# A change to a kernel

A Trainium2 kernel in Tile. Each change is traced through the code before it is run; then its result is given, and at the end why.

## The inputs

From the reference program:

~~~python
D_MODEL = 2048
BATCH = 1
SEQ = 512
DEPTH = 1
N_MIXERS = 2
GRID_W = 64
N_HEADS = 16
HEAD_DIM = D_MODEL // N_HEADS
WIN_H_MAX = 8
WIN_W = 16
CONV_WIDTH = 31
D_FF = 4 * D_MODEL
N_CONV_LAYERS = (DEPTH + N_MIXERS - 1) // N_MIXERS
N_NA_LAYERS = DEPTH // N_MIXERS
NORM_EPS = 1e-5
kernel_name = "hybrid_conformer_natten_encoder"
_drawn_inputs = setup_inputs
def setup_inputs(seed: int = 0) -> dict:
    key = jax.random.key(seed)
    ks = jax.random.split(key, 24)
    def nrm(k, shape, scale):
        return jax.random.normal(k, shape, jnp.float32) * scale
    d = D_MODEL
    return {
        "x": nrm(ks[0], (BATCH, SEQ, d), 1.0),
        "norm_mix_g": 1.0 + nrm(ks[1], (DEPTH, d), 0.02),
        "norm_ffn_g": 1.0 + nrm(ks[2], (DEPTH, d), 0.02),
        "final_norm_g": 1.0 + nrm(ks[3], (d,), 0.02),
        "conv_w_pw1": nrm(ks[4], (N_CONV_LAYERS, d, 2 * d), d ** -0.5),
        "conv_b_pw1": nrm(ks[5], (N_CONV_LAYERS, 2 * d), 0.02),
        "conv_w_dw": nrm(ks[6], (N_CONV_LAYERS, CONV_WIDTH, d), CONV_WIDTH ** -0.5),
        "conv_b_dw": nrm(ks[7], (N_CONV_LAYERS, d), 0.02),
        "conv_ln_g": 1.0 + nrm(ks[8], (N_CONV_LAYERS, d), 0.02),
        "conv_ln_b": nrm(ks[9], (N_CONV_LAYERS, d), 0.02),
        "conv_w_pw2": nrm(ks[10], (N_CONV_LAYERS, d, d), d ** -0.5),
        "conv_b_pw2": nrm(ks[11], (N_CONV_LAYERS, d), 0.02),
        "na_w_qkv": nrm(ks[12], (N_NA_LAYERS, d, 3 * d), d ** -0.5),
        "na_b_qkv": nrm(ks[13], (N_NA_LAYERS, 3 * d), 0.02),
        "na_rpb": nrm(ks[14], (N_NA_LAYERS, N_HEADS, 2 * WIN_H_MAX - 1, 2 * WIN_W - 1), 0.1),
        "na_w_o": nrm(ks[15], (N_NA_LAYERS, d, d), d ** -0.5),
        "na_b_o": nrm(ks[16], (N_NA_LAYERS, d), 0.02),
        "ffn_w_up": nrm(ks[17], (DEPTH, d, D_FF), d ** -0.5),
        "ffn_w_down": nrm(ks[18], (DEPTH, D_FF, d), D_FF ** -0.5),
    }
def setup_inputs(seed=0):
    import zlib
    import numpy as np
    out = dict(_drawn_inputs(seed))
    spreads = {}
    factors = {'norm_mix_g': 4.394,
     'norm_ffn_g': 3.32,
     'final_norm_g': 8.683,
     'conv_b_pw1': 4.394,
     'conv_ln_g': 4.199,
     'conv_ln_b': 4.88,
     'conv_b_pw2': 3.203,
     'conv_b_dw': 7.13}
    for name, (base, spread) in spreads.items():
        noise = np.random.default_rng([zlib.crc32(name.encode()), seed]).standard_normal(out[name].shape)
        drawn = base * np.exp(spread * noise) if base else spread * noise
        out[name] = __import__('jax').numpy.asarray(drawn.astype(out[name].dtype))
    for name, factor in factors.items():
        out[name] = (out[name] * factor).astype(out[name].dtype)
    return out
~~~

## The kernel

This version passes the check below.

~~~python
from contextlib import ExitStack
import concourse.bass as bass
import concourse.tile as tile
from concourse import mybir
from concourse.masks import make_identity
from concourse._compat import with_exitstack
F32 = mybir.dt.float32
F32R = mybir.dt.float32r
AF = mybir.ActivationFunctionType
ALU = mybir.AluOpType
PSUM = bass.MemoryType.PSUM
P = 128
T = 512
D = 2048
DFF = 8192
NK = D // P
CW = 31
HALF = CW // 2
UW = T + CW - 1
EPS = 1e-5
C_GMIX, C_GFFN, C_GFIN, C_BA, C_BG, C_BDW, C_LNG, C_LNB, C_BPW2 = (16 * i for i in range(9))
HT = T // 2
EDGE = HT + 16
POOL_TAPS = [5, 6] * 7 + [9]
LAST_POOL, LAST_PE = (8, 9), (7, 8)
PE_TAPS = max(LAST_PE)
PRE = 2
SQ_ENG = "AAPAAPAAPAAPAAPA"
SHIFT_FROM = 4
WARM = 12
X_AT = (1, 2, 4)
PE_AT = (2, 4)
SPLIT_AT = (1, 4)
TAIL = (20, 6, 4, 2, 3)
LN_AT = ((0, 2, 1), (0, 3, 0), (0, 3, 2))
FF_CHUNK = 1024
FIN_POOL = (3, 7)
@with_exitstack
def conformer_layer(ctx: ExitStack, tc: tile.TileContext, xT, vecs, wdw, w1, w2, wup, wdn, outT):
    nc = tc.nc
    const = ctx.enter_context(tc.tile_pool(name="const", bufs=1))
    acts = ctx.enter_context(tc.tile_pool(name="acts", bufs=1))
    wpool = ctx.enter_context(tc.tile_pool(name="wpool", bufs=4))
    pp = ctx.enter_context(tc.tile_pool(name="pp", bufs=1, space=PSUM))
    ctx.enter_context(tc.manual_schedule(engines={mybir.EngineType.PE}))
    vec = const.tile([P, 144], F32, name="vec")
    wd = const.tile([P, NK, CW], F32, name="wd")
    ones = const.tile([P, P], F32, name="ones")
    nc.vector.memset(ones, 1.0)
    ident = const.tile([P, P], F32, name="ident")
    make_identity(nc, ident)
    tiny = const.tile([P, 1], F32, name="tiny")
    nc.scalar.activation(out=tiny, in_=ones[:, 0:1], func=AF.Sigmoid)
    invd = const.tile([P, 2], F32, name="invd")
    nc.vector.memset(invd[:, 0:1], 1.0 / D)
    nc.vector.memset(invd[:, 1:2], -1.0 / D)
    nmean = const.tile([P, P], F32, name="nmean")
    nc.vector.memset(nmean, -1.0 / P)
    mhalf = const.tile([P, 4], F32, name="mhalf")
    nc.vector.memset(mhalf, -0.5)
    def col(base, k):
        return vec[:, base + k : base + k + 1]
    pieces = []
    w1v = w1.rearrange("(k p) (s c) -> p s k c", p=P, s=2)
    for j in range(NK):
        for k in range(0, NK, 4):
            pieces.append((w1v[:, :, k : k + 4, j * P : (j + 1) * P], [P, 2, 4, P]))
    n_p1 = len(pieces)
    def wide(w, r0, c0):
        pieces.append((w[r0 : r0 + 2 * P, c0 : c0 + 512].rearrange("(k p) c -> p k c", p=P), [P, 2, 512]))
    for g in range(4):
        for k in range(0, NK, 2):
            wide(w2, k * P, g * 512)
    for c in range(DFF // FF_CHUNK):
        for g in range(FF_CHUNK // 512):
            for k in range(0, NK, 2):
                wide(wup, k * P, c * FF_CHUNK + g * 512)
        for g in range(4):
            for k in range(0, FF_CHUNK // P, 2):
                wide(wdn, c * FF_CHUNK + k * P, g * 512)
    raws, prepped = {}, {}
    state = {"raw": 0, "prep": 0}
    def fetch(upto):
        while state["raw"] < min(upto, len(pieces)):
            i = state["raw"]
            src, shape = pieces[i]
            r = wpool.tile(shape, F32, tag="wr", name=f"wr{i}")
            if len(shape) == 4:
                for s in range(2):
                    nc.sync.dma_start(out=r[:, s], in_=src[:, s])
            else:
                nc.sync.dma_start(out=r, in_=src)
            raws[i] = r
            state["raw"] += 1
    def split_hi(i):
        shape = pieces[i][1]
        r = raws[i]
        pool, bufs = (ph1, 1) if i == n_p1 else (wpool, 4)
        hi = pool.tile(shape, F32R, tag="wh", name=f"wh{i}", bufs=bufs)
        lo = pool.tile(shape, F32R, tag="wl", name=f"wl{i}", bufs=bufs)
        prepped[i] = (hi, lo)
        nc.scalar.copy(out=hi, in_=r)
    def split_lo(i, eng):
        r = raws.pop(i)
        hi, lo = prepped[i]
        eng.tensor_tensor(out=lo, in0=r, in1=hi.bitcast(F32), op=ALU.subtract)
    def prep(upto):
        fetch(upto + 2)
        while state["prep"] < min(upto, len(pieces)):
            i = state["prep"]
            state["prep"] += 1
            if i:
                split_hi(i)
                split_lo(i, nc.gpsimd if 1 < i < n_p1 else nc.vector)
                continue
            shape = pieces[i][1]
            r = raws.pop(i)
            hi, lo = (wpool.tile(shape, F32R, tag=t, name=f"{t}{i}") for t in ("wh", "wl"))
            for h in range(2):
                nc.scalar.copy(out=hi[:, h], in_=r[:, h])
                nc.vector.tensor_tensor(out=lo[:, h], in0=r[:, h], in1=hi[:, h].bitcast(F32), op=ALU.subtract)
            prepped[i] = (hi, lo)
    def mm3(out, wh, wl, xh, xl, start, stop, **kw):
        nc.tensor.matmul(out, lhsT=wh, rhs=xh, start=start, stop=False, **kw)
        nc.tensor.matmul(out, lhsT=wh, rhs=xl, start=False, stop=False, **kw)
        nc.tensor.matmul(out, lhsT=wl, rhs=xh, start=False, stop=stop, **kw)
    banks_of = {"mm": 4, "x": 3, "y": 1}
    def bank(tag, name):
        return pp.tile([P, T], F32, tag=tag, name=name, bufs=banks_of[tag])
    def diag(r, name, pool):
        n = r.shape[1]
        dg = pool.tile([P, 4, P], F32, tag="diag", name=f"dg_{name}", bufs=2 if pool is ph1 else 1)[:, 0:n]
        nc.vector.tensor_tensor(
            out=dg,
            in0=ident[:, None, :].to_broadcast([P, n, P]),
            in1=r[:, :, None].to_broadcast([P, n, P]),
            op=ALU.mult,
        )
        return dg
    def spread(dg, out, start=True):
        nc.tensor.matmul(
            out, lhsT=ones, rhs=dg.rearrange("p a b -> p (a b)"), start=start, stop=True, skip_group_check=True
        )
        return out
    def colsum(b, c0, parts, t0, n, first, last, neg=0):
        for i, part in enumerate(parts):
            for t in range(n):
                nc.tensor.matmul(
                    b[:, c0 + t : c0 + t + 1],
                    lhsT=part[:, t0 + t * P : t0 + (t + 1) * P],
                    rhs=invd[:, neg : neg + 1],
                    start=first and i == 0 and t == 0,
                    stop=last and i == len(parts) - 1,
                    skip_group_check=True,
                )
    def rms_scale(b, name, pool, n=4):
        ms = pool.tile([P, n], F32, tag=f"ms{n}", name=f"ms_{name}", bufs=2)
        nc.vector.tensor_scalar_add(out=ms, in0=b[:, 0:n], scalar1=EPS)
        r = pool.tile([P, n], F32, tag=f"rr{n}", name=f"rr_{name}", bufs=2)
        nc.gpsimd.tensor_tensor(out=r, in0=ms, in1=mhalf[:, 0:n], op=ALU.pow)
        return diag(r, name, pool)
    p1 = ExitStack()
    ph1 = p1.enter_context(tc.tile_pool(name="ph1", bufs=2, reuse_waits="tile"))
    warm = bank("y", "warm")
    for _ in range(WARM):
        nc.tensor.matmul(warm[:, 0:P], lhsT=ones, rhs=ones, start=True, stop=True)
    xg = [ph1.tile([P, 4, T], F32, tag=f"v{g}", name=f"x{g}", bufs=1) for g in range(4)]
    def load_x(k, n):
        nc.sync.dma_start(
            out=xg[k // 4][:, k % 4 : k % 4 + n, :],
            in_=xT[k * P : (k + n) * P].rearrange("(k p) t -> p k t", p=P),
        )
    nc.scalar.dma_start(out=vec, in_=vecs)
    load_x(0, 1)
    fetch(1)
    load_x(1, 1)
    load_x(2, 2)
    load_x(4, 2)
    fetch(2)
    load_x(6, 2)
    load_x(8, 4)
    fetch(3)
    load_x(12, 4)
    fetch(4)
    nc.sync.dma_start(out=wd, in_=wdw)
    ubuf = [ph1.tile([P, UW], F32, tag=f"u{i}", name=f"u{i}", bufs=1) for i in range(3)]
    for u in ubuf:
        nc.gpsimd.memset(u[:, 0:HALF], 0.0)
        nc.gpsimd.memset(u[:, HALF + T : UW], 0.0)
    def x_of(k):
        return xg[k // 4][:, k % 4, :]
    def split_scaled(pool, tag, name, src, g):
        hi = pool.tile([P, T], F32R, tag=tag[0], name=f"{name}h", bufs=1)
        lo = pool.tile([P, T], F32R, tag=tag[1], name=f"{name}l", bufs=1)
        nc.scalar.activation(out=hi, in_=src, func=AF.Copy, scale=g)
        nc.vector.scalar_tensor_tensor(
            out=lo, in0=src, scalar=g, in1=hi.bitcast(F32), op0=ALU.mult, op1=ALU.subtract
        )
        return hi, lo
    ah, al = [None] * NK, [None] * NK
    ssp = bank("x", "ssx")
    ss = ph1.tile([P, T], F32, tag="S", name="ss", bufs=1)
    for k in range(NK):
        if k % 4 == 2 or k == 0:
            prep(min((k + 2) // 4 + 1, 4))
        ah[k], al[k] = split_scaled(acts, (f"a{2 * k}", f"a{2 * k + 1}"), f"hx{k}", x_of(k), col(C_GMIX, k))
    for k in range(NK):
        sq = ph1.tile([P, T], F32, tag=("sq", "vt", "pc")[k % 3], name=f"sqx{k}")
        eng = SQ_ENG[k]
        if eng == "A":
            nc.scalar.activation(out=sq, in_=x_of(k), func=AF.Square)
        else:
            (nc.gpsimd if eng == "P" else nc.vector).tensor_mul(out=sq, in0=x_of(k), in1=x_of(k))
        if k == 0:
            nc.vector.tensor_copy(out=ssp, in_=sq)
        else:
            nc.vector.tensor_add(out=ss if k == NK - 1 else ssp, in0=sq, in1=ssp)
    def pw1(j, t0=0, n=T, more=False, hooks=None):
        pa, pg = bank("mm", f"pa{j}_{t0}")[:, 0:n], bank("mm", f"pg{j}_{t0}")[:, 0:n]
        for k in range(0, NK, 4):
            i = 4 * j + k // 4
            prep(min(i + 4, n_p1))
            wh, wl = prepped[i] if more else prepped.pop(i)
            for kk in range(4):
                if hooks and k + kk in hooks:
                    hooks[k + kk]()
                xh, xl = ah[k + kk][:, t0 : t0 + n], al[k + kk][:, t0 : t0 + n]
                for s, b in ((0, pa), (1, pg)):
                    mm3(b, wh[:, s, kk], wl[:, s, kk], xh, xl, k + kk == 0, k + kk == NK - 1)
        return pa, pg
    vg = [None] * 4
    box = {}
    def glu(j, pa, pg, t0=0):
        n = pa.shape[1]
        tg = ph1.tile([P, T], F32, tag="tg", name=f"tg{j}_{t0}", bufs=1)[:, 0:n]
        if j < PRE:
            nc.vector.tensor_mul(out=tg, in0=pg, in1=box["rmix"])
            pg = tg
        nc.scalar.activation(out=tg, in_=pg, func=AF.Sigmoid, bias=col(C_BG, j))
        if j < PRE:
            ta = ph1.tile([P, T], F32, tag="ta", name=f"ta{j}", bufs=1)
            nc.vector.tensor_mul(out=ta, in0=pa, in1=box["rmix"])
            pa = ta
        nc.vector.scalar_tensor_tensor(
            out=ubuf[j % 3][:, HALF + t0 : HALF + t0 + n],
            in0=pa,
            scalar=col(C_BA, j),
            in1=tg,
            op0=ALU.add,
            op1=ALU.mult,
        )
    def conv_parts(j, npool, t0=0, n=T, npe=0):
        u = ubuf[j % 3][:, t0 : t0 + n + CW - 1]
        vt = ph1.tile([P, T], F32, tag="vt", name=f"vt{j}_{t0}")[:, 0:n]
        if t0 == 0:
            box["chain"] = [bank("x", f"acc{j}_{i}") for i in range(2)]
        chain = [b[:, t0 : t0 + n] for b in box["chain"]]
        end = CW - npe
        pc = []
        def on_pool(c):
            pm = ph1.tile([P, T], F32, tag="pm", name=f"pm{j}_{t0}_{c}", bufs=3)[:, 0:n]
            if c == 0:
                nc.scalar.activation(
                    out=pm, in_=u[:, 0:n], func=AF.Identity, scale=wd[:, j, 0:1], bias=col(C_BDW, j)
                )
                pc.append(pm)
                return
            nc.scalar.activation(out=pm, in_=u[:, c : c + n], func=AF.Copy, scale=wd[:, j, c : c + 1])
            pn = ph1.tile([P, T], F32, tag="pc", name=f"pc{j}_{t0}_{c}")[:, 0:n]
            nc.gpsimd.tensor_add(out=pn, in0=pc[-1], in1=pm)
            pc.append(pn)
        def on_vector(c):
            acc = chain[(c - npool) % 2]
            src = acc
            if c == npool and j >= SHIFT_FROM:
                src = box["kb"][:, t0 : t0 + n]
            elif c < npool + 2:
                nc.vector.tensor_scalar_mul(out=acc, in0=u[:, c : c + n], scalar1=wd[:, j, c : c + 1])
                return
            nc.vector.scalar_tensor_tensor(
                out=acc if c < end - 1 else vt,
                in0=u[:, c : c + n],
                scalar=wd[:, j, c : c + 1],
                in1=src,
                op0=ALU.mult,
                op1=ALU.add,
            )
        def join():
            nc.vector.tensor_add(out=vt, in0=vt, in1=chain[(end - npool) % 2])
        return on_pool, on_vector, join, vt, pc
    def conv(j, npool):
        on_pool, on_vector, join, vt, pc = conv_parts(j, npool)
        for c in range(npool):
            on_pool(c)
        for c in range(npool, CW):
            on_vector(c)
        join()
        if j % 4 == 0:
            vg[j // 4] = ph1.tile([P, 4, T], F32, tag=f"v{j // 4}", name=f"v{j // 4}", bufs=1)
        nc.gpsimd.tensor_add(out=vg[j // 4][:, j % 4], in0=vt, in1=pc[-1])
    def conv_pe(acce, t0, n, i0, i1, npe):
        u = ubuf[(NK - 1) % 3]
        for i in range(i0, i1):
            c = CW - 1 - i
            nc.tensor.matmul(
                acce[:, t0 : t0 + n],
                lhsT=box["dgw"][:, i],
                rhs=u[:, t0 + c : t0 + c + n],
                start=i == 0,
                stop=i == npe - 1,
                skip_group_check=True,
            )
    def shift():
        box["kb"] = bank("y", "kb")
        nc.tensor.matmul(box["kb"], lhsT=nmean, rhs=vg[0][:, 0, :], start=True, stop=True)
    def sums(j):
        v = vg[j // 4][:, j % 4, :]
        if j < SHIFT_FROM:
            nc.vector.tensor_add(out=v, in0=v, in1=box["kb"])
        sq = ph1.tile([P, T], F32, tag="sq", name=f"sq{j}")
        nc.scalar.activation(out=sq, in_=v, func=AF.Square)
        box[j] = (v, sq)
        if j == NK - 2:
            return
        if j == 0:
            box["S"] = ph1.tile([P, T], F32, tag="S", name="S", bufs=1)
            box["Q"] = ph1.tile([P, T], F32, tag="Q", name="Q", bufs=1)
            nc.gpsimd.tensor_copy(out=box["S"], in_=v)
            nc.gpsimd.tensor_copy(out=box["Q"], in_=sq)
        else:
            nc.gpsimd.tensor_add(out=box["S"], in0=box["S"], in1=v)
            nc.gpsimd.tensor_add(out=box["Q"], in0=box["Q"], in1=sq)
    def x_sum():
        with tc.high_priority():
            b = bank("x", "cs_mix")
            colsum(b, 0, [ss], 0, 4, True, True)
            box["dg"] = rms_scale(b, "mix", ph1)
    def x_scale():
        with tc.high_priority():
            box["rbank"] = spread(box["dg"], bank("x", "sp_mix"))
            box["rmix"] = ph1.tile([P, T], F32, name="rmix", bufs=1)
            nc.scalar.copy(out=box["rmix"], in_=box["rbank"])
    for j in range(NK - 1):
        banks = pw1(j, hooks={X_AT[1]: x_sum, X_AT[2]: x_scale} if j == X_AT[0] else None)
        if j < PRE - 1:
            held = banks
            continue
        if j == PRE - 1:
            xn = ph1.tile([P, 3, T], F32, tag="xn", name="xn", bufs=1)
            for k in range(NK):
                t = xn[:, k % 3, :]
                if k % 2:
                    nc.gpsimd.tensor_mul(out=t, in0=x_of(k), in1=box["rmix"])
                else:
                    nc.vector.tensor_mul(out=t, in0=x_of(k), in1=box["rbank"])
                ah[k], al[k] = split_scaled(acts, (f"a{2 * k}", f"a{2 * k + 1}"), f"hn{k}", t, col(C_GMIX, k))
            if PRE == 2:
                glu(0, *held)
        glu(j, *banks)
        if j == 3:
            shift()
            for i in range(2):
                sums(i)
        if j >= 1:
            conv(j - 1, POOL_TAPS[j - 1])
            if j >= 3:
                sums(j - 1)
        if j == NK - 3:
            box["dgw"] = ph1.tile([P, PE_TAPS, P], F32, tag="xn", name="dgw", bufs=1)
            for i in range(PE_TAPS):
                c = CW - 1 - i
                nc.scalar.activation(out=box["dgw"][:, i], in_=ident, func=AF.Copy, scale=wd[:, NK - 1, c : c + 1])
    last = NK - 1
    halves = (slice(0, HT), slice(HT, T))
    banks_a = pw1(last, 0, EDGE, more=True)
    fetch(n_p1 + 5)
    state["prep"] = n_p1 + 5
    split_hi(n_p1)
    split_lo(n_p1, nc.vector)
    glu(last, *banks_a)
    conv(last - 1, POOL_TAPS[last - 1])
    sums(last - 1)
    banks_b = pw1(last, HT, HT)
    S, Q = box["S"], box["Q"]
    ordered = {mybir.EngineType.DVE, mybir.EngineType.Activation, mybir.EngineType.Pool}
    sqlast = ph1.tile([P, T], F32, tag="sq", name="sqlast")
    vlast = vg[last // 4][:, last % 4]
    mus = ph1.tile([P, T], F32, name="mus", bufs=1)
    sh = [acts.tile([P, T], F32R, tag=f"a{2 * k}", name=f"sh{k}") for k in range(NK)]
    sl = [acts.tile([P, T], F32R, tag=f"a{2 * k + 1}", name=f"sl{k}") for k in range(NK)]
    st = [{}, {}]
    def ln_sums(h):
        t0 = HT * h
        colsum(cols, 4 * h, [S, box[last - 1][0]], t0, 2, h == 0, False, 1)
        colsum(cols, 4 * h + 2, [Q, box[last - 1][1]], t0, 2, False, False)
    def ln_last(h):
        t0 = HT * h
        colsum(cols, 4 * h, [vlast], t0, 2, False, True, 1)
        colsum(cols, 4 * h + 2, [sqlast], t0, 2, False, True)
    def ln_square(h):
        nc.scalar.activation(out=sqlast[:, halves[h]], in_=vlast[:, halves[h]], func=AF.Square)
    def ln_diag_mean(h):
        st[h]["dm"] = diag(cols[:, 4 * h : 4 * h + 2], f"mu{h}", ph1)
    def ln_mean(h):
        b = rstd[:, 0:HT]
        spread(st[h]["dm"], b, h == 1)
        nc.scalar.copy(out=mus[:, halves[h]], in_=b)
    def ln_m2(h):
        st[h]["m2"] = ph1.tile([P, 2], F32, name=f"m2{h}", bufs=1)
        nc.scalar.activation(out=st[h]["m2"], in_=cols[:, 4 * h : 4 * h + 2], func=AF.Square)
    def ln_var(h):
        st[h]["var"] = ph1.tile([P, 2], F32, name=f"var{h}", bufs=1)
        nc.vector.tensor_sub(out=st[h]["var"], in0=cols[:, 4 * h + 2 : 4 * h + 4], in1=st[h]["m2"])
    def ln_guard(h):
        v = st[h]["var"]
        nc.vector.tensor_scalar(out=v, in0=v, scalar1=0.0, scalar2=EPS, op0=ALU.max, op1=ALU.add)
    def ln_power(h):
        st[h]["r"] = ph1.tile([P, 2], F32, name=f"lnr{h}", bufs=1)
        nc.gpsimd.tensor_tensor(out=st[h]["r"], in0=st[h]["var"], in1=mhalf[:, 0:2], op=ALU.pow)
    def ln_diag_scale(h):
        st[h]["dr"] = diag(st[h]["r"], f"lnr{h}", ph1)
    def ln_scale(h):
        spread(st[h]["dr"], scale_of[h], h == 1)
    tmp = {}
    def ln_a(k, h):
        t = ph1.tile([P, T], F32, tag=("pc", "tg")[k % 2], name=f"lt{k}_{h}", bufs=2 - k % 2)[:, 0:HT]
        nc.gpsimd.tensor_add(out=t, in0=vg[k // 4][:, k % 4, halves[h]], in1=mus[:, halves[h]])
        tmp["t", k, h] = t
    def ln_b(k, h):
        t = ph1.tile([P, T], F32, tag=("vt", "ta")[k % 2], name=f"lu{k}_{h}", bufs=2 - k % 2)[:, 0:HT]
        nc.vector.tensor_mul(out=t, in0=tmp["t", k, h], in1=scale_of[h])
        s = ph1.tile([P, HT], F32, tag="ls", name=f"ls{k}_{h}")
        nc.scalar.activation(out=s, in_=t, func=AF.Silu, scale=col(C_LNG, k), bias=col(C_LNB, k))
        nc.scalar.copy(out=sh[k][:, halves[h]], in_=s)
        tmp["s", k, h] = s
    def ln_c(k, h):
        nc.vector.tensor_sub(
            out=sl[k][:, halves[h]], in0=tmp["s", k, h], in1=sh[k][:, halves[h]].bitcast(F32)
        )
    def ln(k):
        t = ph1.tile([P, T], F32, tag="pc", name=f"lt{k}")
        nc.gpsimd.tensor_add(out=t, in0=vg[k // 4][:, k % 4], in1=mus)
        t2 = ph1.tile([P, T], F32, tag="vt", name=f"lu{k}")
        for h in range(2):
            nc.vector.tensor_mul(out=t2[:, halves[h]], in0=t[:, halves[h]], in1=scale_of[h])
        s = ph1.tile([P, T], F32, tag="pm", name=f"ls{k}", bufs=3)
        nc.scalar.activation(out=s, in_=t2, func=AF.Silu, scale=col(C_LNG, k), bias=col(C_LNB, k))
        nc.scalar.copy(out=sh[k], in_=s)
        nc.vector.tensor_sub(out=sl[k], in0=s, in1=sh[k].bitcast(F32))
    with tc.manual_schedule(engines=ordered):
        acc0, rstd = bank("mm", "acce0"), bank("x", "acce1")
        npool, npe = LAST_POOL[0], LAST_PE[0]
        on_pool, on_vector, join, vt, pc = conv_parts(last, npool, 0, HT, npe)
        npool1, npe1 = LAST_POOL[1], LAST_PE[1]
        on_pool1, on_vector1, join1, vt1, pc1 = conv_parts(last, npool1, HT, HT, npe1)
        taps = list(range(npool1, CW - npe1))
        def some(n):
            for _ in range(n):
                if taps:
                    on_vector1(taps.pop(0))
        for c in range(npool):
            on_pool(c)
            if c in SPLIT_AT:
                split_hi(n_p1 + 1 + SPLIT_AT.index(c))
        for c in range(npool, TAIL[0]):
            on_vector(c)
        conv_pe(acc0, 0, HT, 0, npe, npe)
        glu(last, *(b[:, EDGE - HT : HT] for b in banks_b), EDGE)
        some(1)
        cols = bank("y", "cols")
        scale_of = cols[:, HT:T], rstd[:, HT:T]
        ln_sums(0)
        conv_pe(rstd, HT, HT, 0, PE_AT[0], npe1)
        for c in range(TAIL[0], CW - npe - 2):
            on_vector(c)
        v = vlast[:, halves[0]]
        nc.vector.tensor_add(out=v, in0=pc[-1], in1=acc0[:, halves[0]])
        for c in range(CW - npe - 2, CW - npe):
            on_vector(c)
        join()
        nc.vector.tensor_add(out=v, in0=v, in1=vt)
        for c in range(5):
            on_pool1(c)
            if c == 2:
                split_hi(n_p1 + 3)
        ln_square(0)
        for c in range(5, TAIL[1]):
            on_pool1(c)
        some(TAIL[2])
        ln_last(0)
        conv_pe(rstd, HT, HT, PE_AT[0], PE_AT[1], npe1)
        ln_m2(0)
        ln_diag_mean(0)
        ln_var(0)
        ln_guard(0)
        ln_power(0)
        some(3)
        ln_mean(0)
        nc.scalar.activation(out=tiny, in_=ones[:, 0:1], func=AF.Silu)
        ln_sums(1)
        ln_diag_scale(0)
        ln_scale(0)
        conv_pe(rstd, HT, HT, PE_AT[1], npe1, npe1)
        ln_a(0, 0)
        ln_a(1, 0)
        for c in range(TAIL[1], npool1):
            on_pool1(c)
        some(TAIL[3])
        for k in range(0, 8, 2):
            if k < 6:
                ln_a(k + 2, 0)
                ln_a(k + 3, 0)
            ln_b(k, 0)
            ln_b(k + 1, 0)
            if k == 2:
                v = vlast[:, halves[1]]
                nc.vector.tensor_add(out=v, in0=pc1[-1], in1=rstd[:, halves[1]])
                some(99)
                ln_c(k, 0)
                join1()
                nc.vector.tensor_add(out=v, in0=v, in1=vt1)
                ln_square(1)
                ln_c(k + 1, 0)
            else:
                some(TAIL[4])
                ln_c(k, 0)
                ln_c(k + 1, 0)
            if k < 4:
                split_lo(n_p1 + 1 + k // 2, nc.vector)
        split_lo(n_p1 + 3, nc.gpsimd)
        split_hi(n_p1 + 4)
        split_lo(n_p1 + 4, nc.vector)
    def second_sums():
        ln_last(1)
        with tc.manual_schedule(engines=ordered):
            ln_m2(1)
            ln_diag_mean(1)
            ln_var(1)
            ln_guard(1)
            ln_power(1)
            ln_diag_scale(1)
    def second_mean():
        ln_mean(1)
    def second_scale():
        ln_scale(1)
        with tc.manual_schedule(engines=ordered):
            ln_a(0, 1)
            for k in range(8):
                if k < 7:
                    ln_a(k + 1, 1)
                ln_b(k, 1)
                if k:
                    ln_c(k - 1, 1)
            ln_c(7, 1)
        for k in range(8, NK):
            ln(k)
        p1.close()
    ng = {"n": 0}
    pi = {"i": n_p1}
    def group(nk, rows_hi, rows_lo, hooks=None, split=0):
        n = ng["n"]
        ng["n"] += 1
        banks = box["banks"] = [bank("mm" if n % 2 == 0 else "xxxy"[m], f"g{n}_{m}") for m in range(4)]
        i0 = pi["i"]
        pi["i"] += nk // 2
        spans = [(h * HT, HT, p) for h in range(2) for p in range(split)]
        spans += [(0, T, p) for p in range(split, nk // 2)]
        for t0, w, p in spans:
            prep(i0 + p + 3 if t0 or w == T else min(i0 + p + 3, i0 + split))
            wh, wl = prepped[i0 + p]
            tok = slice(t0, t0 + w)
            order = [(kk, m) for kk in range(2) for m in range(4)]
            if w < T:
                order = [(kk, m) for m in range(4) for kk in range(2)]
            for kk, m in order:
                if hooks and kk == 0 and (t0, p, m) in hooks:
                    hooks[t0, p, m]()
                k = 2 * p + kk
                c = slice(m * P, (m + 1) * P)
                mm3(
                    banks[m][:, tok],
                    wh[:, kk, c],
                    wl[:, kk, c],
                    rows_hi[k][:, tok],
                    rows_lo[k][:, tok],
                    k == 0 and t0 == 0,
                    k == nk - 1,
                    skip_group_check=split > 0,
                )
        return banks
    hT = []
    gh, gl = [], []
    Q2 = None
    for g in range(4):
        hooks = {}
        if g == 0:
            hooks = dict(zip(LN_AT, (second_sums, second_mean, second_scale)))
        banks = group(NK, sh, sl, hooks, split=4 if g == 0 else 0)
        if g == 0:
            ph2 = ctx.enter_context(tc.tile_pool(name="ph2", bufs=2, reuse_waits="tile"))
            for i in range(4):
                t = ph2.tile([P, 4, T], F32, tag=f"h{i}", name=f"h{i}", bufs=1)
                nc.sync.dma_start(out=t, in_=xT[i * 4 * P : (i + 1) * 4 * P].rearrange("(k p) t -> p k t", p=P))
                hT.append(t)
            Q2 = ph2.tile([P, T], F32, tag="Q2", name="Q2", bufs=1)
        for m in range(4):
            k = 4 * g + m
            h = hT[g][:, m, :]
            nc.vector.scalar_tensor_tensor(
                out=h, in0=banks[m], scalar=col(C_BPW2, k), in1=h, op0=ALU.add, op1=ALU.add
            )
            if g < 3:
                hi, lo = split_scaled(ph2, (f"b{2 * k}", f"b{2 * k + 1}"), f"g{k}", h, col(C_GFFN, k))
            else:
                hi, lo = split_scaled(acts, (f"a{16 + 2 * m}", f"a{17 + 2 * m}"), f"g{k}", h, col(C_GFFN, k))
            gh.append(hi)
            gl.append(lo)
            sq = ph2.tile([P, T], F32, tag="sq", name=f"sqh{k}")
            nc.scalar.activation(out=sq, in_=h, func=AF.Square)
            if k == 0:
                nc.gpsimd.tensor_copy(out=Q2, in_=sq)
            else:
                nc.gpsimd.tensor_add(out=Q2, in0=Q2, in1=sq)
    r2 = const.tile([P, T], F32, name="r2")
    def ffn_sum():
        b = bank("x", "cs_ffn")
        colsum(b, 0, [Q2], 0, 4, True, True)
        box["dg"] = rms_scale(b, "ffn", ph2)
    def ffn_scale():
        nc.scalar.copy(out=r2, in_=spread(box["dg"], bank("x", "sp_ffn")))
    ffn_hooks = {(0, 3, 0): ffn_sum, (0, 4, 0): ffn_scale}
    n_chunks = DFF // FF_CHUNK
    kc = FF_CHUNK // P
    Q3 = ph2.tile([P, T], F32, tag="Q2", name="Q3", bufs=1)
    for c in range(n_chunks):
        zh, zl = [], []
        for g in range(kc // 4):
            banks = group(NK, gh, gl, ffn_hooks if c == 0 and g == 0 else None)
            for m in range(4):
                k = 4 * g + m
                t = acts.tile([P, T], F32, tag=f"a{24 + k % 3}", name=f"zt{c}_{k}")
                nc.vector.scalar_tensor_tensor(
                    out=t, in0=banks[m], scalar=0.0, in1=r2, op0=ALU.max, op1=ALU.mult
                )
                z = acts.tile([P, T], F32, tag=f"a{27 + k % 3}", name=f"z{c}_{k}")
                nc.scalar.activation(out=z, in_=t, func=AF.Square)
                hi = acts.tile([P, T], F32R, tag=f"a{2 * k}", name=f"zh{c}_{k}")
                lo = acts.tile([P, T], F32R, tag=f"a{2 * k + 1}", name=f"zl{c}_{k}")
                nc.scalar.copy(out=hi, in_=z)
                nc.vector.tensor_sub(out=lo, in0=z, in1=hi.bitcast(F32))
                zh.append(hi)
                zl.append(lo)
        for g in range(4):
            end = c == n_chunks - 1
            if end and g == 3:
                break
            banks = group(kc, zh, zl)
            for m in range(4):
                k = 4 * g + m
                h = hT[g][:, m, :]
                nc.vector.tensor_add(out=h, in0=h, in1=banks[m])
                if end:
                    sq = ph2.tile([P, T], F32, tag=f"b{k}", name=f"sqo{k}", bufs=1)
                    nc.scalar.activation(out=sq, in_=h, func=AF.Square)
                    nc.scalar.activation(out=h, in_=h, func=AF.Copy, scale=col(C_GFIN, k))
                    if k == 0:
                        nc.vector.tensor_copy(out=Q3, in_=sq)
                    else:
                        nc.vector.tensor_add(out=Q3, in0=Q3, in1=sq)
    sqs = [ph2.tile([P, T], F32, tag=f"b{12 + m}", name=f"sqo{12 + m}", bufs=1) for m in range(4)]
    def finish(t0):
        tok = slice(t0, t0 + HT)
        with tc.manual_schedule(engines=ordered):
            for m in range(4):
                h = hT[3][:, m, tok]
                nc.vector.tensor_add(out=h, in0=h, in1=box["banks"][m][:, tok])
                nc.scalar.activation(out=sqs[m][:, tok], in_=h, func=AF.Square)
                if t0 == 0 and m:
                    nc.vector.tensor_add(out=Q3[:, tok], in0=Q3[:, tok], in1=sqs[m - 1][:, tok])
            if t0 == 0:
                nc.vector.tensor_add(out=Q3[:, tok], in0=Q3[:, tok], in1=sqs[3][:, tok])
            for m in range(4):
                h = hT[3][:, m, tok]
                nc.scalar.activation(out=h, in_=h, func=AF.Copy, scale=col(C_GFIN, 12 + m))
    def fin_sum(t0=0):
        b = bank("mm", f"cs_fin{t0}")
        colsum(b, 0, [Q3] if t0 == 0 else [Q3] + sqs, t0, 2, True, True)
        with tc.manual_schedule(engines=ordered):
            box["dg"] = rms_scale(b, f"fin{t0}", ph2, 2)
    def fin_scale(t0=0):
        tok = slice(t0, t0 + HT)
        rf = spread(box["dg"], bank("mm", f"sp_fin{t0}")[:, 0:HT])
        rfs = ph2.tile([P, T], F32, tag="sq", name=f"rfs{t0}")[:, 0:HT]
        with tc.manual_schedule(engines=ordered):
            nc.scalar.copy(out=rfs, in_=rf)
            for i in range(8):
                h2 = hT[i // 2][:, i % 2 * 2 : i % 2 * 2 + 2, tok]
                if i in FIN_POOL:
                    nc.gpsimd.tensor_mul(out=h2, in0=h2, in1=rfs[:, None, :].to_broadcast([P, 2, HT]))
                else:
                    nc.vector.tensor_mul(out=h2, in0=h2, in1=rf[:, None, :].to_broadcast([P, 2, HT]))
        for i in range(8):
            nc.sync.dma_start(
                out=outT[2 * i * P : 2 * (i + 1) * P, tok].rearrange("(k p) t -> p k t", p=P),
                in_=hT[i // 2][:, i % 2 * 2 : i % 2 * 2 + 2, tok],
            )
    group(
        kc,
        zh,
        zl,
        {(HT, 0, 0): lambda: finish(0), (HT, 0, 3): fin_sum, (HT, 1, 2): fin_scale},
        split=kc // 2,
    )
    finish(HT)
    fin_sum(HT)
    fin_scale(HT)
def kernel(**inputs):
    import numpy as np
    import concourse.bacc as bacc
    from concourse.bass_utils import run_bass_kernel_spmd
    a = {k: np.asarray(v) for k, v in inputs.items()}
    def cols(v):
        return v.reshape(-1, P).T
    arrays = {
        "xT": np.ascontiguousarray(a["x"][0].T),
        "vecs": np.ascontiguousarray(
            np.concatenate(
                [
                    cols(a["norm_mix_g"][0]),
                    cols(a["norm_ffn_g"][0]),
                    cols(a["final_norm_g"]),
                    cols(a["conv_b_pw1"][0]),
                    cols(a["conv_b_dw"][0]),
                    cols(a["conv_ln_g"][0]),
                    cols(a["conv_ln_b"][0]),
                    cols(a["conv_b_pw2"][0]),
                ],
                axis=1,
            )
        ),
        "wdw": np.ascontiguousarray(a["conv_w_dw"][0].reshape(CW, NK, P).transpose(2, 1, 0)),
        "w1": np.ascontiguousarray(a["conv_w_pw1"][0]),
        "w2": np.ascontiguousarray(a["conv_w_pw2"][0]),
        "wup": np.ascontiguousarray(a["ffn_w_up"][0]),
        "wdn": np.ascontiguousarray(a["ffn_w_down"][0]),
    }
    nc = bacc.Bacc("TRN2", target_bir_lowering=False, num_devices=1)
    args = [
        nc.dram_tensor(n, v.shape, mybir.dt.from_np(v.dtype), kind="ExternalInput").ap() for n, v in arrays.items()
    ]
    out = nc.dram_tensor("outT", (D, T), F32, kind="ExternalOutput").ap()
    with tile.TileContext(nc, schedule_with_timeline_sim=True) as tc:
        conformer_layer(tc, *args, out)
    r = run_bass_kernel_spmd(nc, [arrays], core_ids=[0])
    return np.ascontiguousarray(r.results[0]["outT"].T)[None]
~~~

## The check

Each version is built for the chip and then run in the instruction-level simulator with its race detector on. The run must end, and the outputs must be finite and agree with the reference within bounds. A version can fail by a data race, a semaphore race, a deadlock, NaN or inf, wrong values, a read of memory that it has not written, or a refusal by the build. The simulator fills memory that was never written with NaN and refuses most reads of bytes that still belong to an earlier tile. Tile gives a tile its slot at its first write; tiles of one tag take their slots in the order in which the code first writes them, while other ready work may be reordered; a deadlock over slots is found when the kernel is built.

## Change 1, to the kernel above

~~~diff
--- before.py
+++ after.py
@@ -27,7 +27,8 @@
 PRE = 2
 SQ_ENG = "AAPAAPAAPAAPAAPA"
 SHIFT_FROM = 4
-WARM = 12
+WARM = 8
+SQ_LAG, ADD_FROM, FIRST_POOL = 2, 5, 6
 X_AT = (1, 2, 4)
 PE_AT = (2, 4)
 SPLIT_AT = (1, 4)
@@ -109,17 +110,8 @@
         while state["prep"] < min(upto, len(pieces)):
             i = state["prep"]
             state["prep"] += 1
-            if i:
-                split_hi(i)
-                split_lo(i, nc.gpsimd if 1 < i < n_p1 else nc.vector)
-                continue
-            shape = pieces[i][1]
-            r = raws.pop(i)
-            hi, lo = (wpool.tile(shape, F32R, tag=t, name=f"{t}{i}") for t in ("wh", "wl"))
-            for h in range(2):
-                nc.scalar.copy(out=hi[:, h], in_=r[:, h])
-                nc.vector.tensor_tensor(out=lo[:, h], in0=r[:, h], in1=hi[:, h].bitcast(F32), op=ALU.subtract)
-            prepped[i] = (hi, lo)
+            split_hi(i)
+            split_lo(i, nc.gpsimd if FIRST_POOL <= i < n_p1 else nc.vector)
     def mm3(out, wh, wl, xh, xl, start, stop, **kw):
         nc.tensor.matmul(out, lhsT=wh, rhs=xh, start=start, stop=False, **kw)
         nc.tensor.matmul(out, lhsT=wh, rhs=xl, start=False, stop=False, **kw)
@@ -165,23 +157,24 @@
     for _ in range(WARM):
         nc.tensor.matmul(warm[:, 0:P], lhsT=ones, rhs=ones, start=True, stop=True)
     xg = [ph1.tile([P, 4, T], F32, tag=f"v{g}", name=f"x{g}", bufs=1) for g in range(4)]
-    def load_x(k, n):
+    def load_x(k, n=1):
         nc.sync.dma_start(
             out=xg[k // 4][:, k % 4 : k % 4 + n, :],
             in_=xT[k * P : (k + n) * P].rearrange("(k p) t -> p k t", p=P),
         )
     nc.scalar.dma_start(out=vec, in_=vecs)
-    load_x(0, 1)
-    fetch(1)
-    load_x(1, 1)
-    load_x(2, 2)
-    load_x(4, 2)
-    fetch(2)
-    load_x(6, 2)
-    load_x(8, 4)
-    fetch(3)
-    load_x(12, 4)
-    fetch(4)
+    for i in range(4):
+        raws[i] = wpool.tile(pieces[i][1], F32, tag="wr", name=f"wr{i}")
+        prepped[i] = tuple(wpool.tile(pieces[i][1], F32R, tag=t, name=f"{t}{i}") for t in ("wh", "wl"))
+    state["raw"] = state["prep"] = 4
+    for k in range(NK):
+        if k == 0:
+            load_x(k)
+        nc.sync.dma_start(out=raws[k // 4][:, :, k % 4], in_=pieces[k // 4][0][:, :, k % 4])
+        if k and k < 4:
+            load_x(k)
+        elif k and k % 2 == 0:
+            load_x(k, 2)
     nc.sync.dma_start(out=wd, in_=wdw)
     ubuf = [ph1.tile([P, UW], F32, tag=f"u{i}", name=f"u{i}", bufs=1) for i in range(3)]
     for u in ubuf:
@@ -200,21 +193,46 @@
     ah, al = [None] * NK, [None] * NK
     ssp = bank("x", "ssx")
     ss = ph1.tile([P, T], F32, tag="S", name="ss", bufs=1)
-    for k in range(NK):
-        if k % 4 == 2 or k == 0:
-            prep(min((k + 2) // 4 + 1, 4))
-        ah[k], al[k] = split_scaled(acts, (f"a{2 * k}", f"a{2 * k + 1}"), f"hx{k}", x_of(k), col(C_GMIX, k))
-    for k in range(NK):
-        sq = ph1.tile([P, T], F32, tag=("sq", "vt", "pc")[k % 3], name=f"sqx{k}")
-        eng = SQ_ENG[k]
-        if eng == "A":
-            nc.scalar.activation(out=sq, in_=x_of(k), func=AF.Square)
+    sqx = {}
+    def square_x(k):
+        sqx[k] = ph1.tile([P, T], F32, tag=("sq", "vt", "pc")[k % 3], name=f"sqx{k}")
+        if SQ_ENG[k] == "A":
+            nc.scalar.activation(out=sqx[k], in_=x_of(k), func=AF.Square)
         else:
-            (nc.gpsimd if eng == "P" else nc.vector).tensor_mul(out=sq, in0=x_of(k), in1=x_of(k))
+            nc.gpsimd.tensor_mul(out=sqx[k], in0=x_of(k), in1=x_of(k))
+    def add_x(k):
         if k == 0:
-            nc.vector.tensor_copy(out=ssp, in_=sq)
+            nc.vector.tensor_copy(out=ssp, in_=sqx[k])
         else:
-            nc.vector.tensor_add(out=ss if k == NK - 1 else ssp, in0=sq, in1=ssp)
+            nc.vector.tensor_add(out=ss if k == NK - 1 else ssp, in0=sqx[k], in1=ssp)
+    ordered = {mybir.EngineType.DVE, mybir.EngineType.Activation, mybir.EngineType.Pool}
+    with tc.manual_schedule(engines=ordered):
+        todo, added = list(range(NK)), 0
+        for k in range(NK):
+            ah[k], al[k] = split_scaled(acts, (f"a{2 * k}", f"a{2 * k + 1}"), f"hx{k}", x_of(k), col(C_GMIX, k))
+            i, kk = divmod(k, 4)
+            if i == 0 or kk % 2 == 0:
+                part = slice(kk, kk + 1 + (i > 0))
+                r, (hi, lo) = raws[i][:, :, part], prepped[i]
+                nc.scalar.copy(out=hi[:, :, part], in_=r)
+                nc.vector.tensor_tensor(
+                    out=lo[:, :, part], in0=r, in1=hi[:, :, part].bitcast(F32), op=ALU.subtract
+                )
+            if k >= SQ_LAG:
+                square_x(k - SQ_LAG)
+            if k >= ADD_FROM and (k - ADD_FROM) % 2 == 0:
+                add_x(added)
+                added += 1
+        for k in range(NK - SQ_LAG, NK):
+            while added < k - 3:
+                add_x(added)
+                added += 1
+            square_x(k)
+        while added < NK:
+            add_x(added)
+            added += 1
+    for i in range(4):
+        raws.pop(i)
     def pw1(j, t0=0, n=T, more=False, hooks=None):
         pa, pg = bank("mm", f"pa{j}_{t0}")[:, 0:n], bank("mm", f"pg{j}_{t0}")[:, 0:n]
         for k in range(0, NK, 4):
@@ -225,6 +243,13 @@
                 if hooks and k + kk in hooks:
                     hooks[k + kk]()
                 xh, xl = ah[k + kk][:, t0 : t0 + n], al[k + kk][:, t0 : t0 + n]
+                if j == 0:
+                    for w, x, stop in ((wh, xh, False), (wh, xl, False), (wl, xh, k + kk == NK - 1)):
+                        for s, b in ((0, pa), (1, pg)):
+                            nc.tensor.matmul(
+                                b, lhsT=w[:, s, kk], rhs=x, start=k + kk == 0 and x is xh and w is wh, stop=stop
+                            )
+                    continue
                 for s, b in ((0, pa), (1, pg)):
                     mm3(b, wh[:, s, kk], wl[:, s, kk], xh, xl, k + kk == 0, k + kk == NK - 1)
         return pa, pg
@@ -382,7 +407,6 @@
     sums(last - 1)
     banks_b = pw1(last, HT, HT)
     S, Q = box["S"], box["Q"]
-    ordered = {mybir.EngineType.DVE, mybir.EngineType.Activation, mybir.EngineType.Pool}
     sqlast = ph1.tile([P, T], F32, tag="sq", name="sqlast")
     vlast = vg[last // 4][:, last % 4]
     mus = ph1.tile([P, T], F32, name="mus", bufs=1)
~~~

### Trace

1. The hunks in order.
 - Constants: `WARM` falls to 8; `SQ_LAG, ADD_FROM, FIRST_POOL = 2, 5, 6` are new.
 - `prep`: the special path for piece 0 goes; the Pool takes the lo split only from piece 6.
 - Loads: raws 0 to 3 (tag `wr`) and the pairs `wh`/`wl` 0 to 3 are created by hand. `state` is set to 4 and 4. Each k gets its own weight DMA, interleaved with the x loads.
 - Norm preamble: the two loops (split, then square and add) become one interleaved section under `tc.manual_schedule(engines=ordered)`. It touches tags `a0`..`a31`, `wh`, `wl`, `sq`, `vt`, `pc`, the PSUM bank `ssp` and `ss`.
 - `pw1`: for j == 0 the six matmuls of a k-tile are reordered over banks pa and pg.
 - `ordered` is defined earlier and its later definition is removed.

2. Constants and `prep`. WARM only counts matmuls into the bank `warm`, which is read by nothing, and 8 is as valid as 12. For pieces 0 to 3 the prep work now lies outside `prep`, because `state["prep"] = 4`. The first call from `pw1` is `prep(min(0 + 4, n_p1))` = `prep(4)`. It fetches raws 4 and 5 and then does no splits. Raws 4 and 5 need two of the four `wr` slots, which are released by the splits of pieces 0 and 1, placed earlier in the code. The next call, at i = 1, splits piece 4 into a `wh` slot that piece 0 frees after its matmuls. The order is sound.

3. Loads. Are all x rows written? k = 0 loads row tile 0, and k = 1, 2, 3 load tiles 1, 2, 3. Then even k = 4, 6, ..., 14 load two each, covering 4 to 15. Every x tile is written. Weights: `raws[k // 4][:, :, k % 4]` has shape [128, 2, 128], and `pieces[k // 4][0][:, :, k % 4]` has the same shape, since the first four pieces belong to j = 0. All 16 sub-tiles are written. Both accesses have three dims with partitions in dim 0, and the last dim is contiguous. Nothing is missing here.

4. Weight splits. For i = 0, `part = slice(kk, kk + 1)` runs at each kk, which covers 0..3. For i > 0, kk = 0 and kk = 2 give slices 0:2 and 2:4. So hi and lo are fully written before `pw1` reads them. At k = 4 the copy reads sub-tiles 0 and 1 of raw 1, the second loaded by k = 5's DMA, and Tile tracks that dependency. The operands are ACT and DVE over SBUF, which both engines may use.

5. Matmul order for j == 0. At k + kk = 0 the tuple gives start true only for `x is xh and w is wh`, thus once for each of pa and pg, the first matmul in each bank. `stop` is true for the wl product at 15. pa and pg are separate banks, so one group's start clears nothing of the other, as the Trainium skill's PSUM page states the zero region to be one bank. The sums are the same three products.

6. Now the interleaved section, engine by engine. `square_x(k)` creates a tile under `("sq", "vt", "pc")[k % 3]` with no `bufs`, in `ph1`, whose default is `bufs=2`. So each tag holds two squares, and square k needs the slot of square k−6, whose last reader is `add_x(k - 6)` on DVE. In the old code each add followed its own square at once. Here the adds lag, so the question is whether the lag ever exceeds the slots.

7. When do adds come? The condition `k >= ADD_FROM and (k - ADD_FROM) % 2 == 0` gives: trip 5 add 0, trip 7 add 1, trip 9 add 2, trip 11 add 3, trip 13 add 4, trip 15 add 5. Squares come at `square_x(k - SQ_LAG)`: trip 8 square 6, trip 9 square 7, trip 10 square 8, trip 11 square 9, trip 12 square 10, and so on. Squares gain one per trip, adds one per two trips, so the gap grows.

8. Per square, the needed add:
 - square 6 (trip 8) needs add 0 (trip 5): met earlier.
 - square 7 (trip 9) needs add 1 (trip 7): met earlier.
 - square 8 (trip 10, Pool) needs add 2 (trip 9): met earlier.
 - square 9 (trip 11) needs add 3, in the same trip but later in the code. DVE reaches it after lo 11, which needs hi 11 on ACT. ACT issues hi 11 before square 9, so this still resolves.
 - square 10 (trip 12) needs add 4 (trip 13): one trip later.

9. Does square 10 resolve? `SQ_ENG` = "AAPAAPAAPAAPAAPA"; index 10 is A, so it is `nc.scalar.activation` on ACT with tag `vt` (10 % 3 = 1). Earlier `vt` tiles are 1, 4, 7. Tile 1 went to 7 after add 1. The two slots hold 4 and 7. Tile 4 is freed only by add 4, and tile 7 only by add 7, which comes still later, in the tail loop. So square 10 waits on add 4.

10. What lies in front of add 4 on DVE? Trip 13 starts with `split_scaled(... 13 ...)`, whose `nc.vector.scalar_tensor_tensor` reads `hi.bitcast(F32)` of hx13. That hi is written by `nc.scalar.activation(out=hi, in_=src, func=AF.Copy, scale=g)` on ACT in trip 13, which follows square 10 (trip 12) in the ACT order. Then comes `add_x(added)`, also under the ordered DVE.

11. The cycle, then: ACT square 10 waits for a slot freed by DVE add 4; DVE add 4 stands behind DVE lo 13; lo 13 waits for ACT hi 13; hi 13 stands behind ACT square 10. Could the order be relaxed? The section is inside `tc.manual_schedule(engines=ordered)` with DVE, Activation and Pool, so each of these keeps code order, and no reordering opens the cycle. A late release alone would be harmless: raw 68 in `fetch(n_p1 + 5)` is likewise first written before its slot's reader in code, but on another queue with no return edge. Here the return edge exists.

12. Is any other slot available? No: the tag has two buffers, and `vt` appears in `conv_parts` with the same default. The tail `while added < k - 3` loop comes only after trip 15 and cannot help.

13. Remaining places, briefly. `ssp` and `ss` have one writer chain on DVE, in order. `ordered` is used later under the same name and set. `raws.pop(i)` removes entries only after their reads are recorded. No further fault shows there.

14. Weighing. The loads, weight splits and matmul reorder all close. The slot cycle at square 10 is certain on every schedule that keeps the stated engine order, and it comes before any data could be wrong. A deadlock over slots, found during the build's scheduling, is the forecast.

Verdict before the run: it deadlocks (chance of passing: 4 in 100).

### Result

The version deadlocked.

~~~text
DeadlockException: Deadlock detected!
Tile sqx11_256 (needed by I-257, InstTensorTensor from kernel.py::202) is waiting for a slot of tag 'pc' of pool 'ph1' (bufs=2); all of that tag's slots are held by sqx5_211, sqx8_235.
Tile sqx10_250 (needed by I-251, InstActivation from kernel.py::200) is waiting for a slot of tag 'vt' of pool 'ph1' (bufs=2); all of that tag's slots are held by sqx4_205, sqx7_226.
Tile wh7_419 (needed by I-421, InstTensorCopy from kernel.py::103) is waiting for a slot of tag 'wh' of pool 'wpool' (bufs=4); all of that tag's slots are held by wh3_114, wh4_324, wh5_355, wh6_386.
Tile wr10_458 (needed by I-459, InstDMACopy from kernel.py::91) is waiting for a slot of tag 'wr' of pool 'wpool' (bufs=4); all of that tag's slots are held by wr3_113, wr7_352, wr8_383, wr9_416.
If the tiles on a line above must be live at the same time, raise bufs= for their tag or give some of them another tag.
  line 776, in kernel: with tile.TileContext(nc, schedule_with_timeline_sim=True) as tc:
~~~

## Trying a fix

Steps 8 to 11 found this: `sqx10` waits on `vt`, held by `sqx4` and `sqx7`. `sqx11` waits on `pc` (`sqx5`, `sqx8`) for add 5, due at trip 15. A repair must place `add_x(s - 6)` before `square_x(s)`, square 9 included.

~~~diff
--- before.py
+++ after.py
@@ -220,4 +220,7 @@
                 )
             if k >= SQ_LAG:
+                while added < k - SQ_LAG - 5:
+                    add_x(added)
+                    added += 1
                 square_x(k - SQ_LAG)
             if k >= ADD_FROM and (k - ADD_FROM) % 2 == 0:
~~~

The new loop puts add 3 before square 9, add 5 before square 11 and add 7 before square 13; the periodic adds supply 4, 6 and 8. Every reused slot is then freed by earlier code, and each add still follows its square. The tail starts at add 9 and reaches add 15. No space is added. The remaining risk is a fault in the new loads or splits that the deadlock hid, which looks small. Chance of passing: 90 in 100.

The patched version passed the check.

The run confirms that the adds now free the square slots in time; the patched version was not run on a chip. The patch cures the fault and gives up the one-add-per-two-trips lag from trip 11 on. "A repair must place `add_x(s - 6)` before `square_x(s)`, square 9 included" asks too much: square 9 already resolved, its add 3 following in the same trip with no return edge.

## Why change 1 failed

The deciding rule is that a tile of a full tag waits for the last use of an earlier tile, and in pinned queues that use may not stand behind the waiting instruction. The two slots come from the code's `bufs=2`, the order from `tc.manual_schedule(engines=ordered)`. The passing kernel wrote each add right after its square, and its DVE, ACT and Pool order was not pinned there.

On a chip. The build stops while the instructions are being ordered, so no program exists and nothing reaches a chip.

The trace in hindsight. Steps 8 to 11 decided it, and they hold. Square 9 resolves as step 8 says, and the message lists no wait for it.

To carry over. When a change makes producers run ahead of the consumers that free their slots inside a section of pinned engine order, count for each tile whether the freeing read precedes it in code, and if not, follow the engine queues for a return edge.
